# A change to a kernel

A Trainium2 kernel in Tile. Each change is traced through the code before it is run; then its result is given, and at the end why.

## The inputs

From the reference program:

~~~python
D_MODEL = 1024
BATCH = 1
SEQ = 1024
DEPTH = 1
RET_HEADS = 4
RET_HEAD_DIM = 128
RET_WIDTH = RET_HEADS * RET_HEAD_DIM
RET_CHUNK = 128
ROPE_BASE = 10000.0
SGU_GROUPS = 4
SGU_GROUP_DIM = 128
SGU_WIDTH = SGU_GROUPS * SGU_GROUP_DIM
SGU_CHUNK = 128
MIX_WIDTH = RET_WIDTH + SGU_WIDTH
PROJ_WIDTH = 4 * RET_WIDTH + 2 * SGU_WIDTH
D_FF = 2816
CONV_WIDTH = 3
EPS = 1e-6
kernel_name = "hymba_style_retention_sgu_convffn"
_first_inputs = setup_inputs
_narrow_inputs = setup_inputs
_drawn_inputs = setup_inputs
def setup_inputs(seed: int = 0) -> dict:
    key = jax.random.key(seed)
    ks = jax.random.split(key, 16)
    f32 = jnp.float32
    nrm = lambda k, shape, scale: jax.random.normal(k, shape, f32) * scale
    return {
        "x": nrm(ks[0], (BATCH, SEQ, D_MODEL), 1.0),
        "mix_norm_g": 1.0 + nrm(ks[1], (DEPTH, D_MODEL), 0.01),
        "w_in": nrm(ks[2], (DEPTH, D_MODEL, PROJ_WIDTH), D_MODEL ** -0.5),
        "ret_norm_g": 1.0 + nrm(ks[3], (DEPTH, RET_WIDTH), 0.01),
        "sgu_ln_g": 1.0 + nrm(ks[4], (DEPTH, SGU_GROUPS, SGU_GROUP_DIM), 0.01),
        "sgu_ln_b": nrm(ks[5], (DEPTH, SGU_GROUPS, SGU_GROUP_DIM), 0.01),
        "sgu_w_s": nrm(ks[6], (DEPTH, SGU_GROUPS, SGU_CHUNK, SGU_CHUNK), SGU_CHUNK ** -0.5),
        "sgu_b_s": 1.0 + nrm(ks[7], (DEPTH, SGU_GROUPS, SGU_CHUNK), 0.01),
        "w_out": nrm(ks[8], (DEPTH, MIX_WIDTH, D_MODEL), MIX_WIDTH ** -0.5),
        "ffn_norm_g": 1.0 + nrm(ks[9], (DEPTH, D_MODEL), 0.01),
        "w_up": nrm(ks[10], (DEPTH, D_MODEL, 2 * D_FF), D_MODEL ** -0.5),
        "conv_w": nrm(ks[11], (DEPTH, CONV_WIDTH, 2 * D_FF), CONV_WIDTH ** -0.5),
        "conv_b": nrm(ks[12], (DEPTH, 2 * D_FF), 0.01),
        "w_down": nrm(ks[13], (DEPTH, D_FF, D_MODEL), D_FF ** -0.5),
        "final_norm_g": 1.0 + nrm(ks[14], (D_MODEL,), 0.01),
    }
def setup_inputs(seed=0):
    import zlib
    import numpy as np
    out = dict(_first_inputs(seed))
    spreads = {}
    factors = {'mix_norm_g': 5.241,
     'ret_norm_g': 8.0,
     'sgu_ln_g': 8.0,
     'sgu_ln_b': 8.0,
     'sgu_b_s': 8.0,
     'ffn_norm_g': 8.0,
     'conv_b': 8.0,
     'final_norm_g': 5.738}
    for name, (base, spread) in spreads.items():
        noise = np.random.default_rng([zlib.crc32(name.encode()), seed]).standard_normal(out[name].shape)
        drawn = base * np.exp(spread * noise) if base else spread * noise
        out[name] = __import__('jax').numpy.asarray(drawn.astype(out[name].dtype))
    for name, factor in factors.items():
        out[name] = (out[name] * factor).astype(out[name].dtype)
    return out
def setup_inputs(seed=0):
    out = dict(_narrow_inputs(seed))
    wider = {'ret_norm_g': 8.2,
     'sgu_ln_g': 11.4,
     'sgu_ln_b': 10.43,
     'sgu_b_s': 8.06,
     'ffn_norm_g': 5.55,
     'conv_b': 5.52,
     'final_norm_g': 6.42}
    for name, times in wider.items():
        mean = out[name].mean()
        out[name] = (mean + times * (out[name] - mean)).astype(out[name].dtype)
    return out
def setup_inputs(seed=0):
    import zlib
    import numpy as np
    out = dict(_drawn_inputs(seed))
    spreads = {}
    factors = {}
    for name, (base, spread) in spreads.items():
        noise = np.random.default_rng([zlib.crc32(name.encode()), seed]).standard_normal(out[name].shape)
        drawn = base * np.exp(spread * noise) if base else spread * noise
        out[name] = __import__('jax').numpy.asarray(drawn.astype(out[name].dtype))
    for name, factor in factors.items():
        out[name] = (out[name] * factor).astype(out[name].dtype)
    return out
~~~

## The kernel

This version passes the check below. Parts that the changes do not touch are left out, as marked.

~~~python
import math
from contextlib import ExitStack
import numpy as np
import concourse.bass as bass
import concourse.tile as tile
from concourse import mybir
from concourse._compat import with_exitstack
F32 = mybir.dt.float32
F32R = mybir.dt.float32r
AF = mybir.ActivationFunctionType
ALU = mybir.AluOpType
P = 128
D = 1024
S = 1024
KT = D // P
NCH = S // P
NH = 4
NG = 4
FF = 2816
FT = FF // P
HALF = 512
EPS = 1e-6
PAIR = (P, 2, HALF)
KH = FT // 2
NB = 4 * KH
def host_constants():
    f = np.float32
    half = P // 2
    inv = np.power(10000.0, -np.arange(half) / half).astype(f)
    ang = (np.arange(S, dtype=f)[:, None] * inv[None, :]).astype(f)
    cos, sin = np.cos(ang).astype(f), np.sin(ang).astype(f)
    cosT = np.concatenate([cos.T, cos.T], 0)
    sinT = np.concatenate([sin.T, -sin.T], 0)
    lg = np.log(f(1.0) - np.power(f(2.0), f(-5.0) - np.arange(NH, dtype=f))).astype(f)
    pos = np.arange(P, dtype=f)
    diff = pos[None, :] - pos[:, None]
    scale = f(P ** -0.5)
    dm = np.where(diff[None] >= 0, np.exp(lg[:, None, None] * np.maximum(diff, f(0))[None]), f(0)).astype(f)
    maskT = (dm * scale).transpose(1, 0, 2)
    kdec = (np.exp(lg[:, None] * (f(P) - f(1) - pos)[None]).astype(f) * scale).T
    qdec = np.exp(lg[:, None] * (pos + f(1))[None]).astype(f)
    cdec = np.exp(lg * f(P)).astype(f)
    tri = (pos[:, None] <= pos[None, :]).astype(f)
    return {
        "mq": np.ascontiguousarray(np.stack([maskT, np.broadcast_to(qdec[None], (P, NH, P))], 2).astype(f)),
        "rope": np.ascontiguousarray(np.stack([cosT, sinT], 1).astype(f)),
        "kdec": np.ascontiguousarray(kdec.astype(f)),
        "tri": tri,
        "ident": np.eye(P, dtype=f),
        "cdec": [float(c) for c in cdec],
    }
HC = host_constants()
VEC = {"g1": (0, 8), "g2": (8, 8), "gf": (16, 8), "gr": (24, 4), "lng": (28, 4), "kdec": (32, 4), "cw": (36, 132), "cb": (168, 44)}
NVEC = 212
@with_exitstack
def decoder_layer(ctx, tc, io, out):
    nc = tc.nc
    cp = ctx.enter_context(tc.tile_pool(name="cp", bufs=1))
    up = ctx.enter_context(tc.tile_pool(name="up", bufs=38))
    hp = ctx.enter_context(tc.tile_pool(name="hp", bufs=4))
    wp = ctx.enter_context(tc.tile_pool(name="wp", bufs=3))
    sp = ctx.enter_context(tc.tile_pool(name="sp", bufs=2))
    pp = ctx.enter_context(tc.tile_pool(name="pp", bufs=4, space=bass.MemoryType.PSUM))
    dp = ctx.enter_context(tc.tile_pool(name="dp", bufs=1, space=bass.MemoryType.DRAM))
    def U(name, dt=F32, shape=(P, 1024)):
        return up.tile(list(shape), dt, tag="u", name=name)
    def H(name, shape=(P, 512)):
        return hp.tile(list(shape), F32, tag="h", name=name)
    def A(name):
        return pp.tile([P, HALF], F32, tag="acc", name=name, bufs=5)
    def M(name, shape=(P, 512)):
        return pp.tile(list(shape), F32, tag="sm", name=name, bufs=3)
    def W(name):
        return wp.tile([P, 8, P], F32, tag="w", name=name, bufs=4)
    vec = cp.tile([P, NVEC], F32, name="vec")
    ident = cp.tile([P, P], F32, name="ident")
    ones = cp.tile([P, P], F32, name="ones")
    tri = cp.tile([P, P], F32, name="tri")
    epst = cp.tile([P, 1], F32, name="epst")
    mhalf = cp.tile([P, 8], F32, name="mhalf")
    rc1 = cp.tile([P, 8], F32, name="rc1")
    def V(key, j=None):
        o, n = VEC[key]
        return vec[:, o:o + n] if j is None else vec[:, o + j:o + j + 1]
    ng1 = cp.tile([P, 8], F32, name="ng1")
    hs = lambda t, h: t[:, h * HALF:(h + 1) * HALF]
    cut = lambda n: slice(n * P, (n + 1) * P)
    def split_w(src, name, tile=None, eng=None):
        n = src.shape[1]
        if tile:
            wh, wl = tile(name + "h"), tile(name + "l")
        else:
            wh = wp.tile([P, 8, P], F32R, tag="wh", name=name + "h")
            wl = wp.tile([P, 8, P], F32R, tag="wl", name=name + "l")
        nc.scalar.activation(wh[:, :n], src, AF.Copy)
        (eng or nc.vector).tensor_tensor(wl[:, :n], src, wh[:, :n].bitcast(F32), ALU.subtract)
        return wh, wl
    def split_dma(src, name):
        h, l = [wp.tile([P, 8, P], F32R, tag=f"w{x}", name=name + x) for x in "hl"]
        nc.gpsimd.dma_start(h, src)
        nc.scalar.activation(l, h.bitcast(F32), AF.Copy, scale=-1.0)
        nc.gpsimd.dma_start(l, src, accum_op=ALU.add)
        return h, l
    def load_w(src, name, n=KT, tile=None):
        w = W(name)
        nc.sync.dma_start(w[:, :n], src)
        return split_w(w[:, :n], name, tile)
    def split(src, name):
        h, l = U(name + "h", F32R, src.shape), U(name + "l", F32R, src.shape)
        nc.scalar.activation(h, src, AF.Copy)
        nc.vector.tensor_tensor(l, src, h.bitcast(F32), ALU.subtract)
        return h, l
    def mm(ps, w, r):
        wh, wl = w
        n = len(r)
        for k in range(n):
            rh, rl = r[k]
            for t, (a, b) in enumerate(((wh, rh), (wh, rl), (wl, rh))):
                a = a[k] if isinstance(a, list) else a[:, k]
                nc.tensor.matmul(ps, a, b, start=(k == 0 and t == 0), stop=(k == n - 1 and t == 2))
    def product(ps, w, r, start, part=None):
        wh, wl = w
        n = len(r)
        todo = [(wh, k, b) for k in range(n) for b in r[k]] + [(wl, k, r[k][0]) for k in range(n)]
        for i, (a, k, b) in list(enumerate(todo))[part or slice(None)]:
            nc.tensor.matmul(ps, a[:, k], b, start=(start and i == 0), stop=(i == 3 * n - 1), skip_group_check=not start)
    def UW(name):
        return U(name, F32, (P, 8, P))
    class Unit:
        def __init__(u, ws, R, name, tile=W, kh=4):
            u.wa, u.wb = ws
            u.kh = kh
            u.a = [u.wa[:, o:o + kh] for o in (0, kh)] if not isinstance(u.wa, list) else u.wa
            u.R, u.name, u.tile = R, name, tile
        def sub(u, o, a, b, op=ALU.subtract, eng=None):
            (eng or nc.vector).tensor_tensor(o, a, b, op)
        def prep(u, src, key, eng=None):
            h, l = split_w(src, u.name + key, eng=eng)
            return [(h[:, o:o + u.kh], l[:, o:o + u.kh]) for o in range(0, src.shape[1], u.kh)]
        def prep_a(u, eng=None):
            u.La = u.prep(u.wa, "a", eng)
        def sums_s(u, eng=None):
            k = u.kh
            u.s = s = u.tile(u.name + "s")[:, :2 * k]
            u.sub(s[:, :k], u.wb[:, :k], u.wb[:, k:], ALU.add, eng)
            u.sub(s[:, k:], s[:, :k], u.a[0], eng=eng)
        def split_s(u):
            u.Ls = u.prep(u.s, "b")
        def prep_s(u):
            u.sums_s()
            u.split_s()
        def sums_t(u, eng=None):
            k = u.kh
            u.t = t = u.tile(u.name + "t")[:, :2 * k]
            u.sub(t[:, k:], u.s[:, k:], u.a[1], eng=eng)
            u.sub(t[:, :k], u.a[0], u.wb[:, :k], eng=eng)
        def split_t(u):
            u.Lt = u.prep(u.t, "c")
        def prep_t(u):
            u.sums_t()
            u.split_t()
        def prep_b(u):
            u.Lb = u.prep(u.wb[:, u.kh:], "d")[0]
        def m1(u, bank=A):
            u.X = bank(u.name + "X")
            product(u.X, u.La[0], u.R["R11"], True)
        def n1(u):
            u.s1 = H(u.name + "p1")
            nc.scalar.activation(u.s1, u.X, AF.Copy)
        def m2(u):
            u.Z = A(u.name + "Z")
            product(u.Z, u.La[1], u.R["R21"], True)
        def n2(u):
            u.ra = U(u.name + "ra")
            u.sub(hs(u.ra, 0), u.Z, u.s1, ALU.add)
        def m5(u):
            u.Y = A(u.name + "Y")
            product(u.Y, u.Ls[0], u.R["T1"], True)
        def n5(u):
            u.s5 = H(u.name + "p5")
            nc.scalar.activation(u.s5, u.Y, AF.Copy, scale=-1.0)
        def m6(u):
            product(u.X, u.Ls[1], u.R["T2"], False)
        def n6(u):
            u.s6 = H(u.name + "p6")
            nc.scalar.activation(u.s6, u.X, AF.Copy)
        def m3(u):
            product(u.Y, u.Lt[1], u.R["R22"], False)
        def n3(u):
            u.sub(hs(u.ra, 1), u.s6, u.Y)
        def m7(u):
            product(u.X, u.Lt[0], u.R["T3"], False)
        def n7(u):
            u.rb = U(u.name + "rb")
            u.sub(hs(u.rb, 1), u.X, u.s5, ALU.add)
        def m4(u):
            product(u.X, u.Lb, u.R["T4"], False)
        def n4(u):
            nc.scalar.activation(hs(u.rb, 0), u.X, AF.Copy)
        def p(u, i, *k):
            getattr(u, f"m{i}")(*k)
            getattr(u, f"n{i}")()
    def load_pair(srcs, name, tile=W):
        ws = [tile(f"{name}w{j}")[:, :src.shape[1]] for j, src in enumerate(srcs)]
        for w, src in zip(ws, srcs):
            nc.sync.dma_start(w, src)
        return ws
    def finish(u):
        u.prep_s()
        u.p(5)
        u.p(6)
        u.prep_t()
        u.p(3)
        u.p(7)
        u.prep_b()
        u.p(4)
        return u.ra, u.rb
    def unit(srcs, R, name):
        u = Unit(load_pair(srcs, name), R, name)
        if name[0] == "u":
            h, l = split_dma(srcs[0], name + "a")
            u.La = [(h[:, o:o + 4], l[:, o:o + 4]) for o in (0, 4)]
        else:
            u.prep_a()
        u.p(1)
        u.p(2)
        return finish(u)
    def block(R, key, parts):
        R[key] = []
        for j, p in enumerate(parts):
            h, l = split(p, f"{key}{j}")
            R[key] += [(h[:, m], l[:, m]) for m in range(p.shape[1])]
    def sub2(eng, o, a, b):
        for j in range(2):
            eng.tensor_tensor(o[j], a[j], b[j], ALU.subtract)
    def both(us, *names):
        for n in names:
            for u in us:
                u.p(n) if isinstance(n, int) else getattr(u, n)()
    wk = [H(f"wk0{j}", (P, 4, P)) for j in range(2)]
    wq, wsv = W("wq0"), W("wsv0")
    wv, wg = UW("wv0"), UW("wg0")
    raw = [[U(f"x{half}{j}", F32, PAIR) for j in range(4)] for half in range(2)]
    r11, r21, r12, r22 = raw[0][:2], raw[0][2:], raw[1][:2], raw[1][2:]
    nc.vector.memset(ones, 1.0)
    nc.vector.memset(epst, EPS)
    nc.vector.memset(mhalf, -0.5)
    with tc.manual_schedule(engines={mybir.EngineType.SP}):
        def ldx(half, j):
            nc.sync.dma_start(raw[half][j], io["xT"][:, 2 * j:2 * j + 2, half * HALF:(half + 1) * HALF])
        nc.sync.dma_start(vec, io["vec"])
        nc.sync.dma_start(wk[0], io["w_in"][:, 4, :4])
        ldx(0, 0)
        ldx(0, 1)
        nc.sync.dma_start(wk[1], io["w_in"][:, 4, 4:])
        nc.sync.dma_start(wv, io["w_in"][:, 8])
        ldx(0, 2)
        ldx(0, 3)
        nc.sync.dma_start(wsv, io["w_in"][:, 20])
        ldx(1, 0)
        ldx(1, 1)
        nc.sync.dma_start(wq, io["w_in"][:, 0])
        ldx(1, 2)
        ldx(1, 3)
        nc.sync.dma_start(wg, io["w_in"][:, 12])
    R = {k: [] for k in ("R11", "R21", "T1", "T2", "R22", "T3", "T4")}
    def hi_lo(key, t, j=None):
        h, l = [U(f"{key}{len(R[key])}{i}", F32R, PAIR) for i in "hl"]
        if j is None:
            nc.scalar.activation(h, t, AF.Copy)
            nc.vector.tensor_tensor(l, t, h.bitcast(F32), ALU.subtract)
        else:
            for m in range(2):
                nc.scalar.activation(h[:, m], t[:, m], AF.Identity, scale=V("g1", 2 * j + m))
            for m in range(2):
                nc.vector.scalar_tensor_tensor(l[:, m], t[:, m], V("g1", 2 * j + m), h[:, m].bitcast(F32), ALU.mult, ALU.subtract)
        R[key] += [(h[:, m], l[:, m]) for m in range(2)]
    def cast_dma(key, t):
        h, l = [U(f"{key}{len(R[key])}{i}", F32R, PAIR) for i in "hl"]
        nc.gpsimd.dma_start(h, t)
        R[key] += [(h[:, m], l[:, m]) for m in range(2)]
        return h, l, t
    def negated(h, l, *_):
        nc.scalar.activation(l, h.bitcast(F32), AF.Copy, scale=-1.0)
    def add_dma(h, l, t):
        nc.gpsimd.dma_start(l, t, accum_op=ALU.add)
    def gain(t, j, key="g1"):
        g = (V("g1") if key == "g1" else ng1)[:, 2 * j:2 * j + 2]
        for m in range(2):
            nc.scalar.activation(t[:, m], t[:, m], AF.Identity, scale=g[:, m:m + 1])
    def combine(o, x, j, y, op=ALU.subtract):
        for m in range(2):
            nc.vector.scalar_tensor_tensor(o[:, m], x[:, m], V("g1", 2 * j + m), y[:, m], ALU.mult, op)
    a0, b0 = us = [Unit([wk, wq], R, "A0"), Unit([wv, wg], R, "B0", UW)]
    g0 = Unit([wsv, None], R, "G0")
    def split_a(u, j):
        h, l = split_w(u.a[j], f"{u.name}a{j}")
        u.La += [(h, l)]
    xn = []
    ss1 = sp.tile([P, 8], F32, tag="ss", name="ss1")
    def load_xn(a, b):
        for n in range(a, b):
            xn.append(U(f"xn{n}"))
            nc.sync.dma_start(xn[n], io["xN"][:, n])
    def squares(a, b):
        for n in range(a, b):
            nc.scalar.activation(xn[n], xn[n], AF.Square, accum_out=ss1[:, n:n + 1])
    def part(u, key, i, src):
        if key not in u.parts:
            u.parts[key] = [wp.tile([P, 8, P], F32R, tag=f"w{x}", name=u.name + key + x) for x in "hl"]
        o = slice(4 * i, 4 * i + 4)
        h, l = [t[:, o] for t in u.parts[key]]
        nc.scalar.activation(h, src[:, o], AF.Copy)
        return lambda: nc.vector.tensor_tensor(l, src[:, o], h.bitcast(F32), ALU.subtract)
    def halves_of(u, key):
        h, l = u.parts[key]
        return [(h[:, o:o + 4], l[:, o:o + 4]) for o in (0, 4)]
    def s_part(u, i):
        if not i:
            u.s = u.tile(u.name + "s")
            u.sub(u.s[:, :4], u.wb[:, :4], u.wb[:, 4:], ALU.add)
        else:
            u.sub(u.s[:, 4:], u.s[:, :4], u.a[0])
        return part(u, "b", i, u.s)
    def t_part(u, i):
        if i:
            u.t = u.tile(u.name + "t")
            u.sub(u.t[:, 4:], u.s[:, 4:], u.a[1])
        else:
            u.sub(u.t[:, :4], u.a[0], u.wb[:, :4])
        return part(u, "c", i, u.t)
    for u in (a0, b0, g0):
        u.parts = {}
    with tc.manual_schedule(engines={mybir.EngineType.PE, mybir.EngineType.DVE, mybir.EngineType.Activation, mybir.EngineType.Pool}):
        a0.La = []
        split_a(a0, 0)
        hi_lo("R11", r11[0], 0)
        hi_lo("R11", r11[1], 1)
        a0.m1()
        split_a(a0, 1)
        b0.prep_a()
        b0.m1()
        hi_lo("R21", r21[0], 2)
        nc.vector.tensor_scalar(ng1, V("g1"), -1.0, None, ALU.mult)
        a0.n1()
        hi_lo("R21", r21[1], 3)
        a0.m2()
        g0.prep_a()
        b0.n1()
        b0.m2()
        gain(r12[0], 0, "-")
        combine(r11[0], r11[0], 0, r12[0], ALU.add)
        a0.n2()
        gain(r12[1], 1, "-")
        g0.m1(M)
        hi_lo("T1", r11[0])
        combine(r11[1], r11[1], 1, r12[1], ALU.add)
        gain(r22[0], 2)
        b0.n2()
        nc.gpsimd.dma_start(r12[0], r22[0], accum_op=ALU.add)
        r22d = [cast_dma("R22", r22[0])]
        hi_lo_h = U("T12h", F32R, PAIR), U("T12l", F32R, PAIR)
        nc.scalar.activation(hi_lo_h[0], r11[1], AF.Copy)
        f = s_part(a0, 0)
        nc.vector.tensor_tensor(hi_lo_h[1], r11[1], hi_lo_h[0].bitcast(F32), ALU.subtract)
        R["T1"] += [(hi_lo_h[0][:, m], hi_lo_h[1][:, m]) for m in range(2)]
        f()
        gain(r22[1], 3)
        g0.n1()
        g0.m2()
        f = s_part(b0, 0)
        f()
        nc.gpsimd.dma_start(r12[1], r22[1], accum_op=ALU.add)
        r22d.append(cast_dma("R22", r22[1]))
        a0.Ls = halves_of(a0, "b")
        b0.Ls = halves_of(b0, "b")
        a0.m5()
        b0.m5()
        T2c = lambda j: nc.vector.tensor_tensor(r11[j], r22[j], r11[j], ALU.add)
        T2c(0)
        t = [[U(f"T2{j}{i}", F32R, PAIR) for i in "hl"] for j in range(2)]
        T2h = lambda j: nc.scalar.activation(t[j][0], r11[j], AF.Copy)
        T2l = lambda j: nc.vector.tensor_tensor(t[j][1], r11[j], t[j][0].bitcast(F32), ALU.subtract)
        R["T2"] = [(h[:, m], l[:, m]) for h, l in t for m in range(2)]
        T2h(0)
        f = s_part(a0, 1)
        a0.n5()
        T2c(1)
        T2h(1)
        negated(*r22d[0])
        negated(*r22d[1])
        T2l(0)
        T2l(1)
        f()
        a0.m6()
        t3d = [cast_dma("T3", r12[j]) for j in range(2)]
        f = s_part(b0, 1)
        h = t_part(a0, 1)
        b0.n5()
        f()
        h()
        b0.m6()
        f = t_part(b0, 1)
        for x in r22d:
            add_dma(*x)
        f()
        g0.n2()
        a0.n6()
        for x in t3d:
            negated(*x)
        for x in t3d:
            add_dma(*x)
        a0.Lt = halves_of(a0, "c")
        b0.Lt = halves_of(b0, "c")
        f = t_part(a0, 0)
        h = t_part(b0, 0)
        f()
        h()
        b0.n6()
        a0.m3()
        b0.m3()
        g0.wb = W("G0w1")
        nc.sync.dma_start(g0.wb, io["w_in"][:, 16])
        combine(r21[0], r21[0], 2, r11[0])
        hi_lo("T4", r21[0])
        a0.n3()
        combine(r21[1], r21[1], 3, r11[1])
        b0.n3()
        hi_lo("T4", r21[1])
        a0.prep_b()
        a0.m7()
        b0.m7()
        a0.n7()
        b0.prep_b()
        f = s_part(g0, 0)
        a0.m4()
        h = s_part(g0, 1)
        f()
        h()
        b0.n7()
        load_xn(0, 4)
        f = t_part(g0, 1)
        b0.m4()
        f()
        f = t_part(g0, 0)
        f()
        squares(0, 2)
        a0.n4()
        g0.Ls, g0.Lt = halves_of(g0, "b"), halves_of(g0, "c")
        g0.m5()
        squares(2, 3)
        load_xn(4, NCH)
        b0.n4()
        g0.m6()
        g0.n5()
        squares(3, 4)
        g0.prep_b()
        g0.n6()
        g0.m3()
        squares(4, 6)
        g0.n3()
        squares(6, NCH)
    rope = [U("cosR"), U("sinR")]
    nc.sync.dma_start(ident, io["ident"])
    for j in range(2):
        nc.sync.dma_start(rope[j], io["rope"][:, j])
    nc.sync.dma_start(tri, io["tri"])
    early = [(u.ra, u.rb) for u in us]
    def rstd_columns(ss, width, name):
        n = ss.shape[1]
        ms = sp.tile([P, 8], F32, tag="ms", name=name + "ms")
        nc.vector.tensor_scalar(ms[:, :n], ss, 1.0 / width, EPS, ALU.mult, ALU.add)
        rc = sp.tile([P, 8], F32, tag="rc", name=name + "rc")
        nc.gpsimd.tensor_tensor(rc[:, :n], ms[:, :n], mhalf[:, :n], ALU.pow)
        return rc
    nc.vector.tensor_copy(rc1, rstd_columns(ss1, D, "r1"))
    rb1 = U("rb1")
    dg = U("dg", F32, (P, 8, P))
    nc.vector.tensor_tensor(dg, ident.unsqueeze(1).to_broadcast([P, 8, P]), rc1.unsqueeze(2).to_broadcast([P, 8, P]), ALU.mult)
    for half in range(2):
        ps = M(f"r1bc{half}")
        nc.tensor.matmul(ps, ones, dg[:, half * 4:(half + 1) * 4], start=True, stop=True)
        nc.scalar.activation(hs(rb1, half), ps, AF.Copy)
    for j in range(2):
        nc.vector.tensor_tensor(rope[j], rope[j], rb1, ALU.mult)
    mixd = dp.tile([P, 8, S], F32, name="mixd")
    chunks = lambda t: t.rearrange("p (n c) -> p n c", c=P)
    def rotate(t, b):
        nc.vector.tensor_tensor(b[0:64], t[64:128], rope[1][64:128], ALU.mult)
        nc.vector.tensor_tensor(b[64:128], t[0:64], rope[1][0:64], ALU.mult)
        nc.vector.tensor_tensor(t, t, rope[0], ALU.mult)
        nc.gpsimd.tensor_tensor(t, t, b, ALU.add)
    def small4(name, f, n=4):
        ps = M(name, (P, 4, P))
        for j in range(n):
            f(ps[:, j], j)
        return ps
    def mixed(half):
        cols = slice(half * HALF, (half + 1) * HALF)
        rows = [(0, 2), (4, 6), (2, 3), (6, 7)]
        ld = [U(f"mr{half}{a}", F32, (P, b - a, HALF)) for a, b in rows]
        for t, (a, b) in zip(ld, rows):
            nc.sync.dma_start(t, mixd[:, a:b, cols])
        res = []
        for t, (a, b) in zip(ld, rows):
            hi, lo = split(t, f"mx{half}{a}")
            res += [(hi[:, m], lo[:, m]) for m in range(b - a)]
        return res
    MIX = [0, 1, 4, 5, 2, 6, 3, 7]
    for h in range(NH):
        hc = sp.tile([P, 4, P], F32, tag="hc", name=f"hc{h}")
        nc.sync.dma_start(hc[:, 0:2], io["mq"][:, h])
        kT, qT = early[0] if h == 0 else unit([io["w_in"][:, 4 + h], io["w_in"][:, h]], R, f"A{h}")
        kn, sT = U(f"kn{h}", F32, (P, 8, P)), U(f"sT{h}", F32, (P, 8, P))
        rotate(kT, kn.rearrange("p a b -> p (a b)"))
        rotate(qT, sT.rearrange("p a b -> p (a b)"))
        for half in range(2):
            pk = small4(f"pk{h}{half}", lambda o, j: nc.tensor.transpose(o, kT[:, cut(half * 4 + j)], ident))
            nc.scalar.activation(kn[:, half * 4:half * 4 + 4], pk, AF.Identity, scale=V("kdec", h))
        for half in range(2):
            ps = small4(f"pS{h}{half}", lambda o, j: nc.tensor.matmul(o, kT[:, cut(half * 4 + j)], qT[:, cut(half * 4 + j)], start=True, stop=True))
            nc.vector.tensor_tensor(sT[:, half * 4:half * 4 + 4], ps, hc[:, 0].unsqueeze(1).to_broadcast([P, 4, P]), ALU.mult)
        qd = chunks(qT)
        nc.gpsimd.tensor_tensor(qd, qd, hc[:, 1].unsqueeze(1).to_broadcast([P, 8, P]), ALU.mult)
        vT, sg = early[1] if h == 0 else unit([io["w_in"][:, 8 + h], io["w_in"][:, 12 + h]], R, f"B{h}")
        v = chunks(vT)
        pv = [small4(f"pv{h}{half}", lambda o, j: nc.tensor.transpose(o, vT[:, cut(half * 4 + j)], ident)) for half in range(2)]
        for half in range(2):
            nc.vector.tensor_tensor(v[:, half * 4:half * 4 + 4], pv[half], rc1[:, half * 4:half * 4 + 4].unsqueeze(2).to_broadcast([P, 4, P]), ALU.mult)
        nc.vector.tensor_tensor(sg, sg, rb1, ALU.mult)
        nc.scalar.activation(sg, sg, AF.Silu)
        pkv = [small4(f"pkv{h}{half}", lambda o, j: nc.tensor.matmul(o, kn[:, half * 4 + j], v[:, half * 4 + j], start=True, stop=True), 4 - half) for half in range(2)]
        st = kn
        for n in range(NCH - 1):
            src = pkv[n // 4][:, n % 4]
            if n == 0:
                nc.vector.tensor_copy(st[:, 0], src)
            else:
                nc.vector.scalar_tensor_tensor(st[:, n], st[:, n - 1], HC["cdec"][h], src, ALU.mult, ALU.add)
        ss = sp.tile([P, 8], F32, tag="ss", name=f"oss{h}")
        def attend(n):
            def f(o, j):
                nc.tensor.matmul(o, sT[:, n + j], v[:, n + j], start=True, stop=(n + j == 0))
                if n + j:
                    nc.tensor.matmul(o, qd[:, n + j], st[:, n + j - 1], start=False, stop=True)
            return f
        pos = [small4(f"po{h}{half}", attend(half * 4)) for half in range(2)]
        for half, po in enumerate(pos):
            lo = half * 4
            on = sT[:, lo:lo + 4]
            for j in range(4):
                nc.scalar.activation(on[:, j], po[:, j], AF.Square, accum_out=ss[:, lo + j:lo + j + 1])
            rc = rstd_columns(ss[:, lo:lo + 4], P, f"o{h}{half}")
            nc.vector.tensor_tensor(on, po, rc[:, :4].unsqueeze(2).to_broadcast([P, 4, P]), ALU.mult)
            pt = small4(f"pt{h}{half}", lambda o, j: nc.tensor.transpose(o, on[:, j], ident))
            nc.vector.scalar_tensor_tensor(hs(sg, half), pt.rearrange("p a b -> p (a b)"), V("gr", h), hs(sg, half), ALU.mult, ALU.mult)
        if h < NH - 1:
            nc.sync.dma_start(mixd[:, h], sg)
        g = h
        ws, cb = hc[:, 2], hc[:, 3]
        nc.sync.dma_start(ws, io["wsT"][:, g])
        nc.gpsimd.tensor_tensor(ws, ws, tri, ALU.mult)
        lb = sp.tile([P, P], F32, tag="lb", name=f"lb{g}", bufs=1)
        nc.sync.dma_start(lb, io["lnb"][g].partition_broadcast(P))
        nc.sync.dma_start(cb, io["bs"][g].partition_broadcast(P))
        pc = M(f"pc{g}", (P, P))
        nc.tensor.matmul(pc, lb, ws, start=True, stop=True)
        nc.vector.tensor_tensor(cb, pc, cb, ALU.add)
        if g:
            svT, u = unit([io["w_in"][:, 20 + g], io["w_in"][:, 16 + g]], R, f"G{g}")
        else:
            g0.p(7)
            g0.p(4)
            svT, u = g0.ra, g0.rb
        if g == NG - 1:
            mx = [mixed(0), None]
            direct = [split(sg, "mx3")]
        nc.vector.tensor_tensor(u, u, rb1, ALU.mult)
        nc.scalar.activation(u, u, AF.Gelu)
        sv = chunks(svT)
        pt = [small4(f"psv{g}{half}", lambda o, j: nc.tensor.transpose(o, svT[:, cut(half * 4 + j)], ident)) for half in range(2)]
        bst = sp.tile([P, 8, 6], F32, tag="bst", name=f"bst{g}")
        mv = sp.tile([P, 8, 2], F32, tag="mv", name=f"mv{g}")
        for n in range(NCH):
            nc.scalar.activation(sv[:, n], pt[n // 4][:, n % 4], AF.Gelu, scale=rc1[:, n:n + 1])
        for n in range(NCH):
            nc.vector.bn_stats(bst[:, n], sv[:, n])
            nc.vector.bn_aggr(mv[:, n], bst[:, n])
        rv = rstd_columns(mv[:, :, 1], 1.0, f"v{g}")
        for n in range(NCH):
            nc.vector.tensor_scalar(sv[:, n], sv[:, n], mv[:, n, 0:1], rv[:, n:n + 1], ALU.subtract, ALU.mult)
        if g == NG - 1:
            mx[1] = mixed(1)
        pm = [small4(f"pmx{g}{half}", lambda o, j: nc.tensor.matmul(o, sv[:, half * 4 + j], ws, start=True, stop=True)) for half in range(2)]
        for half in range(2):
            m = sv[:, half * 4:half * 4 + 4]
            nc.vector.scalar_tensor_tensor(m, pm[half], V("lng", g), cb.unsqueeze(1).to_broadcast([P, 4, P]), ALU.mult, ALU.add)
            (nc.gpsimd if g < NG - 1 else nc.vector).tensor_tensor(hs(u, half), hs(svT, half), hs(u, half), ALU.mult)
        if g < NG - 1:
            nc.sync.dma_start(mixd[:, 4 + g], u)
    class Norm:
        def __init__(u, parts, name):
            u.parts, u.name, u.n = parts, name, parts[0].shape[1]
        def columns(u):
# ... lines 605 to 609 left out
            rc = sp.tile([P, 8], F32, tag="rc", name=u.name + "rc")
            if len(u.parts) > 1:
                nc.vector.reduce_sum(rc[:, :nb], pc.rearrange("p (a b) -> p b a", b=nb), axis=mybir.AxisListType.X)
                pc = rc[:, :nb]
            nc.scalar.activation(rc[:, :nb], pc, AF.Sqrt, scale=1.0 / D, bias=epst)
            nc.vector.reciprocal(rc[:, :nb], rc[:, :nb])
            u.dg = H(u.name + "dg")[:, :u.n].rearrange("p (a b) -> p a b", b=P)
            nc.vector.tensor_tensor(u.dg, ident.unsqueeze(1).to_broadcast([P, nb, P]), rc[:, :nb].unsqueeze(2).to_broadcast([P, nb, P]), ALU.mult)
        def spread(u):
            u.rs = M(u.name)[:, :u.n]
            nc.tensor.matmul(u.rs, ones, u.dg, start=True, stop=True)
            return u.rs
    x2d = dp.tile([P, 8, S], F32, name="x2d")
    direct.append(split(u, "mx7"))
    for half in range(2):
        mx[half] += [tuple(hs(t, half) for t in d) for d in direct]
    R = {}
# ... lines 627 to 629 left out
    KEEP = (0, 1, 4, 5, 6, 7)
    ORDER = [6, 7, 4, 5, 2, 3]
    Ur = lambda name: U(name, F32R, (P, 8, P))
    class Out:
        def __init__(u, th, n):
            u.th, u.n, u.cols = th, n, slice(th * HALF, (th + 1) * HALF)
            u.w = wo.pop(n) if n in wo else load_w(io["w_out"][:, n], f"wo{th}{n}", tile=Ur if th == 0 and n in KEEP[2:] else None)
            if th == 0 and n in KEEP:
                wo[n] = u.w
            if n % 2 == 0:
                t = U(f"xr{th}{n}", F32, PAIR)
                nc.sync.dma_start(t, io["xT"][:, n:n + 2, u.cols])
                xr[th][n // 2] = t
        def product(u):
            u.ps = A(f"po{u.th}{u.n}")
            mm(u.ps, [[t[:, k] for k in MIX] for t in u.w], mx[u.th])
        def residual(u):
            u.y = xr[u.th][u.n // 2][:, u.n % 2]
            nc.vector.tensor_tensor(u.y, u.ps, u.y, ALU.add)
            if u.n % 2:
                nc.sync.dma_start(x2d[:, u.n - 1:u.n + 1, u.cols], xr[u.th][u.n // 2])
        def square(u):
            u.sq = sqs[u.th] if u.n == 0 else H(f"xq{u.th}{u.n}")
            nc.scalar.activation(u.sq, u.y, AF.Square)
        def add(u):
            if u.n:
                nc.vector.tensor_tensor(sqs[u.th], sqs[u.th], u.sq, ALU.add)
        def all(u):
            for f in (u.product, u.residual, u.square, u.add):
                f()
    def prescaled(th):
        return [U(f"nx{th}{j}", F32, PAIR) for j in range(4)]
    def prescale(nx, th, n):
        nc.scalar.activation(nx[n // 2][:, n % 2], xr[th][n // 2][:, n % 2], AF.Identity, scale=V("g2", n))
    def scale(eng, t, rs):
        eng.tensor_tensor(t, t, rs.unsqueeze(1).to_broadcast(list(PAIR)), ALU.mult)
    for th, n in [(0, 0), (0, 1), (1, 0), (1, 1)]:
        Out(th, n).all()
# ... lines 668 to 678 left out
    for t in nx0:
        scale(nc.vector, t, rs)
    r11, r21 = nx0[:2], nx0[2:]
    block(R, "R11", r11)
# ... lines 683 to 697 left out
    r12, r22 = nx1[:2], nx1[2:]
    o1, o2 = outs[-2:]
    def sub(o, a, b):
        nc.vector.tensor_tensor(o, a, b, ALU.subtract)
    def block_of(key, parts):
        R[key] = []
        for j, t in enumerate(parts):
            h, l = split(t, f"{key}{j}")
            R[key] += [(h[:, m], l[:, m]) for m in range(2)]
# ... lines 707 to 762 left out
    BLK = {k: i for i, k in enumerate(("R11", "R21", "R22", "T1", "T3", "T4", "T2"))}
    gbs = [dp.tile([P, 7, n, HALF], F32, name=f"gb{n}") for n in (KH - 1, 1)]
    halves = lambda t: t.rearrange("p (a b) -> p a b", b=HALF)
    class Taps:
        def __init__(u, r, i):
            u.r, u.i = r, i
        def last(u):
            u.t = U(f"cv{u.i}")
            nc.scalar.activation(u.t, u.r, AF.Identity, scale=V("cw", 88 + u.i), bias=V("cb", u.i))
        def tap(u, d):
            nc.vector.scalar_tensor_tensor(u.t[:, d:], u.r[:, :S - d], V("cw", 88 - 44 * d + u.i), u.t[:, d:], ALU.mult, ALU.add)
        def all(u):
            u.last()
            u.tap(1)
            u.tap(2)
            return u.t
    def silu(t):
        nc.scalar.activation(t, t, AF.Silu)
    def gate(i, a, b, eng=None):
        (eng or nc.vector).tensor_tensor(a, a, b, ALU.mult)
        g[i] = halves(a)
    g = {}
    def conv(ra, rb, i):
        a = Taps(ra, i).all()
        silu(a)
        gate(i, a, Taps(rb, FT + i).all())
    def blocks_of(j):
        e, o = g.pop(2 * j), g.pop(2 * j + 1)
        gb, j = gbs[j // (KH - 1)], j % (KH - 1)
        nc.gpsimd.dma_start(gb[:, 0, j], e[:, 0])
        nc.gpsimd.dma_start(gb[:, 1:3, j], o)
        for x, y, z in ((e[:, 0], e[:, 1], e[:, 0]), (e[:, 1], o[:, 1], e[:, 1]), (o[:, 1], o[:, 1], e[:, 0]), (o[:, 0], o[:, 0], o[:, 1])):
            nc.gpsimd.tensor_tensor(x, y, z, ALU.subtract)
        nc.gpsimd.dma_start(gb[:, 3:5, j], e)
        nc.gpsimd.dma_start(gb[:, 5:7, j], o)
    class Up(Unit):
        def __init__(u, i):
            u.i = i
            super().__init__(load_pair([io["w_up"][:, j] for j in (i, FT + i)], f"u{i}"), R, f"u{i}")
            u.prep_a()
    KEY = {1: "R11", 2: "R21", 5: "T1", 6: "T2", 7: "T3", 4: "T4", 3: "R22"}
    SEQ = [2, 1, 5, 6, 3, 7, 4]
    wd = io["w_down"]
    a1, a2, b1, b2 = [wd[:, i, j] for i in range(2) for j in range(2)]
    SRC = {1: [a1], 2: [a2], 4: [b2], 5: [b1, b2], 6: [a1], 3: [a2], 7: [a1, b1]}
# ... lines 808 to 823 left out
    def last_act(i, x):
        e = U(f"g{i}e", F32R, PAIR)
        nc.scalar.activation(e[:, 0], x, AF.Copy)
        nc.vector.tensor_tensor(e[:, 1], x, e[:, 0].bitcast(F32), ALU.subtract)
        act[i].append((e[:, 0], e[:, 1]))
    def load_wt(i, t):
        lo, n = 8 * t, min(8, NB - 8 * t)
# ... lines 831 to 853 left out
    def load_x2(n):
        x2[n] = U(f"x2{n}")
        nc.sync.dma_start(x2[n], x2d[:, n])
    def down(ps, i, p, start, ks, stop, cols=slice(0, HALF)):
        first = start
        todo = [(k, s) for k in ks for s in range(2)] + [(k, 2) for k in ks]
        for n, (k, s) in enumerate(todo):
            w, r = wts[i][p * KH + k], act[i][k]
            nc.tensor.matmul(ps, w[s // 2], r[s % 2][:, cols], start=first, stop=stop and n == len(todo) - 1, skip_group_check=True)
            first = False
    def acc(n, half, ps):
        o = hs(x2[n], half)
        nc.vector.tensor_tensor(o, ps, o, ALU.add)
    PREP = {2: [(load_act, j) for j in range(5)]}
# ... lines 868 to 871 left out
    def prep(i, n):
        for f, j in PREP[i][:n]:
            f(i, j)
        PREP[i] = PREP[i][n:]
    todo = [*early, finish(u2)]
    done = 0
    def conv_next():
        nonlocal done
        conv(*todo[done], done)
        if done % 2:
            blocks_of(done // 2)
        done += 1
    for i in range(3, FT - 2):
        todo.append(unit([io["w_up"][:, i], io["w_up"][:, FT + i]], R, f"u{i}"))
        while len(todo) - done > max(0, 3 - (i - 3) // 3):
            conv_next()
# ... lines 888 to 918 left out
    last_act(2, o[:, 0])
    last1 = U("g1e", F32R, PAIR)
    nc.scalar.activation(last1[:, 0], e[:, 0], AF.Copy)
    nc.vector.tensor_tensor(last1[:, 1], e[:, 0], last1[:, 0].bitcast(F32), ALU.subtract)
    blocks_of(KH - 1)
    sq = U("sq3")
    class Block:
        def __init__(u, b0, nb):
            u.blk, u.nb, u.key, u.n, u.t = slice(b0, b0 + nb), nb, b0, 0, None
        def square(u, n, add=True):
            u.t = H(f"x3q{u.key}{n}")[:, :u.nb] if u.n else sq[:, u.blk]
            nc.scalar.activation(u.t, x2[n][:, u.blk], AF.Square)
            if add and u.n:
                nc.vector.tensor_tensor(sq[:, u.blk], sq[:, u.blk], u.t, ALU.add)
            u.n += 1
        def norm(u, last=False):
            u.nr = Norm([sq[:, u.blk]] + [u.t] * last, f"r3{u.key}")
            u.nr.columns()
        def store(u, n):
            y = x2[n][:, u.blk]
            nc.vector.scalar_tensor_tensor(y, y, V("gf", n), u.nr.rs, ALU.mult, ALU.mult)
            nc.sync.dma_start(out[:, n, u.blk], y)
    ba, bb, bc = Block(HALF, HALF), Block(0, 256), Block(256, 256)
    X = [None] * 4
    Z = [M(f"dZ{p}") for p in range(3)] + [A("dZ3")]
# ... lines 944 to 946 left out
    for p in range(4):
        down(Z[p], 2, p, False, [KH - 1], True)
        if p:
            load_x2(2 * p + 2) if p < 3 else None
        acc(2 * p, 0, Z[p])
    prep(1, 20)
    act[1].append((last1[:, 0], last1[:, 1]))
    for i, nxt in zip(SEQ[1:-1], SEQ[2:]):
        for p in range(4):
# ... lines 956 to 971 left out
    with tc.manual_schedule(engines={mybir.EngineType.PE, mybir.EngineType.DVE, mybir.EngineType.Activation}):
        def squares(b, ns):
            return [lambda n=n: b.square(n) for n in ns]
        def stores(b, ns):
            return [lambda n=n: b.store(n) for n in ns]
        todo = [squares(ba, (1, 3)), squares(ba, (5, 7)), [ba.norm], [lambda: ba.nr.spread()] + stores(ba, range(2)),
                stores(ba, range(2, 6)), [bb.norm] + stores(ba, range(6, 8)), [lambda: bb.nr.spread()] + stores(bb, range(8)), []]
        for k in range(8):
# ... lines 980 to 983 left out
            y = x2[2 * p + 1][:, b.blk]
            nc.vector.tensor_tensor(y, ps, y, ALU.add)
            b.square(2 * p + 1, k < 7)
            for f in todo[k]:
# ... lines 988 to 991 left out
            bc.store(n)
def kernel(**inputs):
    import concourse.bacc as bacc
    from concourse.bass_utils import run_bass_kernel_spmd
    a = {k: np.asarray(v) for k, v in inputs.items()}
    c = np.ascontiguousarray
    def cols(w, kt):
        j = w.shape[1] // P
        return c(w.reshape(kt, P, j, P).transpose(1, 2, 0, 3))
    def per_part(v):
        return v.reshape(-1, P).T
    x = a["x"][0]
    vec = np.concatenate([
        per_part(a["mix_norm_g"][0]), per_part(a["ffn_norm_g"][0]), per_part(a["final_norm_g"]),
        per_part(a["ret_norm_g"][0]), per_part(a["sgu_ln_g"][0]), HC["kdec"],
        per_part(a["conv_w"][0]), per_part(a["conv_b"][0])], axis=1)
    arrays = {
        "xT": c(x.T.reshape(KT, P, S).transpose(1, 0, 2)),
        "xN": c(x.reshape(NCH, P, D).transpose(1, 0, 2)),
        "w_in": cols(a["w_in"][0], KT),
        "w_out": cols(a["w_out"][0], KT),
        "w_up": cols(a["w_up"][0], KT),
        "w_down": c(cols(a["w_down"][0], FT).reshape(P, 4, 2, FT // 2, 2, P).transpose(0, 2, 4, 1, 3, 5).reshape(P, 2, 2, NB, P)),
        "vec": c(vec),
        "wsT": c(a["sgu_w_s"][0].transpose(2, 0, 1)),
        "lnb": c(a["sgu_ln_b"][0]),
        "bs": c(a["sgu_b_s"][0]),
        **{k: HC[k] for k in ("rope", "mq", "tri", "ident")},
    }
    nc = bacc.Bacc("TRN2", target_bir_lowering=False, num_devices=1)
    io = {k: nc.dram_tensor(f"in_{k}", v.shape, F32, kind="ExternalInput").ap() for k, v in arrays.items()}
    out = nc.dram_tensor("out_0", (P, KT, S), F32, kind="ExternalOutput").ap()
    with tile.TileContext(nc, schedule_with_timeline_sim=True) as tc:
        decoder_layer(tc, io, out)
    r = run_bass_kernel_spmd(nc, [{f"in_{k}": v for k, v in arrays.items()}], core_ids=[0])
    o = r.results[0]["out_0"]
    return c(o.transpose(2, 1, 0).reshape(1, S, D))
~~~

## The check

Each version is built for the chip and then run in the instruction-level simulator with its race detector on. The run must end, and the outputs must be finite and agree with the reference within bounds. A version can fail by a data race, a semaphore race, a deadlock, NaN or inf, wrong values, a read of memory that it has not written, or a refusal by the build. The simulator fills memory that was never written with NaN and refuses most reads of bytes that still belong to an earlier tile. Tile gives a tile its slot at its first write; tiles of one tag take their slots in the order in which the code first writes them, while other ready work may be reordered; a deadlock over slots is found when the kernel is built.

## Change 1, to the kernel above

~~~diff
--- before.py
+++ after.py
@@ -30,19 +30,20 @@
     ang = (np.arange(S, dtype=f)[:, None] * inv[None, :]).astype(f)
     cos, sin = np.cos(ang).astype(f), np.sin(ang).astype(f)
     cosT = np.concatenate([cos.T, cos.T], 0)
-    sinT = np.concatenate([sin.T, -sin.T], 0)
+    sinT = np.concatenate([-sin.T, sin.T], 0)
     lg = np.log(f(1.0) - np.power(f(2.0), f(-5.0) - np.arange(NH, dtype=f))).astype(f)
     pos = np.arange(P, dtype=f)
     diff = pos[None, :] - pos[:, None]
     scale = f(P ** -0.5)
-    dm = np.where(diff[None] >= 0, np.exp(lg[:, None, None] * np.maximum(diff, f(0))[None]), f(0)).astype(f)
+    dm = np.where(diff[None] >= 0, np.exp(-lg[:, None, None] * (pos + f(1))[None, :, None]), f(0)).astype(f)
     maskT = (dm * scale).transpose(1, 0, 2)
     kdec = (np.exp(lg[:, None] * (f(P) - f(1) - pos)[None]).astype(f) * scale).T
-    qdec = np.exp(lg[:, None] * (pos + f(1))[None]).astype(f)
+    qdec = np.exp(lg[:, None] * (pos + f(1))[None]).astype(f).T
     cdec = np.exp(lg * f(P)).astype(f)
     tri = (pos[:, None] <= pos[None, :]).astype(f)
     return {
-        "mq": np.ascontiguousarray(np.stack([maskT, np.broadcast_to(qdec[None], (P, NH, P))], 2).astype(f)),
+        "mask": np.ascontiguousarray(maskT.astype(f)),
+        "qdec": np.ascontiguousarray(np.concatenate([qdec, qdec * qdec / f(P)], 1).astype(f)),
         "rope": np.ascontiguousarray(np.stack([cosT, sinT], 1).astype(f)),
         "kdec": np.ascontiguousarray(kdec.astype(f)),
         "tri": tri,
@@ -50,8 +51,8 @@
         "cdec": [float(c) for c in cdec],
     }
 HC = host_constants()
-VEC = {"g1": (0, 8), "g2": (8, 8), "gf": (16, 8), "gr": (24, 4), "lng": (28, 4), "kdec": (32, 4), "cw": (36, 132), "cb": (168, 44)}
-NVEC = 212
+VEC = {"g1": (0, 8), "g2": (8, 8), "gf": (16, 8), "gr": (24, 4), "lng": (28, 4), "kdec": (32, 4), "cw": (36, 132), "cb": (168, 44), "qdec": (212, 4), "qd2": (216, 4)}
+NVEC = 220
 @with_exitstack
 def decoder_layer(ctx, tc, io, out):
     nc = tc.nc
@@ -358,7 +359,6 @@
         gain(r22[0], 2)
         b0.n2()
         nc.gpsimd.dma_start(r12[0], r22[0], accum_op=ALU.add)
-        r22d = [cast_dma("R22", r22[0])]
         hi_lo_h = U("T12h", F32R, PAIR), U("T12l", F32R, PAIR)
         nc.scalar.activation(hi_lo_h[0], r11[1], AF.Copy)
         f = s_part(a0, 0)
@@ -371,11 +371,15 @@
         f = s_part(b0, 0)
         f()
         nc.gpsimd.dma_start(r12[1], r22[1], accum_op=ALU.add)
-        r22d.append(cast_dma("R22", r22[1]))
+        t3d = [cast_dma("T3", r12[j]) for j in range(2)]
         a0.Ls = halves_of(a0, "b")
         b0.Ls = halves_of(b0, "b")
         a0.m5()
         b0.m5()
+        r22d = [(*[U(f"R22{j}{i}", F32R, PAIR) for i in "hl"], r22[j]) for j in range(2)]
+        R["R22"] = [(h[:, m], l[:, m]) for h, l, _ in r22d for m in range(2)]
+        for h, _, t in r22d:
+            nc.scalar.activation(h, t, AF.Copy)
         T2c = lambda j: nc.vector.tensor_tensor(r11[j], r22[j], r11[j], ALU.add)
         T2c(0)
         t = [[U(f"T2{j}{i}", F32R, PAIR) for i in "hl"] for j in range(2)]
@@ -393,7 +397,6 @@
         T2l(1)
         f()
         a0.m6()
-        t3d = [cast_dma("T3", r12[j]) for j in range(2)]
         f = s_part(b0, 1)
         h = t_part(a0, 1)
         b0.n5()
@@ -404,29 +407,29 @@
         for x in r22d:
             add_dma(*x)
         f()
-        g0.n2()
-        a0.n6()
         for x in t3d:
             negated(*x)
         for x in t3d:
             add_dma(*x)
+        f = t_part(a0, 0)
         a0.Lt = halves_of(a0, "c")
+        a0.n6()
+        h = t_part(b0, 0)
         b0.Lt = halves_of(b0, "c")
-        f = t_part(a0, 0)
-        h = t_part(b0, 0)
+        combine(r21[0], r21[0], 2, r11[0])
         f()
-        h()
         b0.n6()
         a0.m3()
         b0.m3()
         g0.wb = W("G0w1")
         nc.sync.dma_start(g0.wb, io["w_in"][:, 16])
-        combine(r21[0], r21[0], 2, r11[0])
         hi_lo("T4", r21[0])
+        combine(r21[1], r21[1], 3, r11[1])
+        h()
         a0.n3()
-        combine(r21[1], r21[1], 3, r11[1])
+        hi_lo("T4", r21[1])
         b0.n3()
-        hi_lo("T4", r21[1])
+        g0.n2()
         a0.prep_b()
         a0.m7()
         b0.m7()
@@ -466,14 +469,14 @@
         nc.sync.dma_start(rope[j], io["rope"][:, j])
     nc.sync.dma_start(tri, io["tri"])
     early = [(u.ra, u.rb) for u in us]
-    def rstd_columns(ss, width, name):
+    def rstd_columns(ss, scale, name):
         n = ss.shape[1]
         ms = sp.tile([P, 8], F32, tag="ms", name=name + "ms")
-        nc.vector.tensor_scalar(ms[:, :n], ss, 1.0 / width, EPS, ALU.mult, ALU.add)
+        nc.vector.tensor_scalar(ms[:, :n], ss, scale, EPS, ALU.mult, ALU.add)
         rc = sp.tile([P, 8], F32, tag="rc", name=name + "rc")
         nc.gpsimd.tensor_tensor(rc[:, :n], ms[:, :n], mhalf[:, :n], ALU.pow)
         return rc
-    nc.vector.tensor_copy(rc1, rstd_columns(ss1, D, "r1"))
+    nc.vector.tensor_copy(rc1, rstd_columns(ss1, 1.0 / D, "r1"))
     rb1 = U("rb1")
     dg = U("dg", F32, (P, 8, P))
     nc.vector.tensor_tensor(dg, ident.unsqueeze(1).to_broadcast([P, 8, P]), rc1.unsqueeze(2).to_broadcast([P, 8, P]), ALU.mult)
@@ -486,10 +489,11 @@
     mixd = dp.tile([P, 8, S], F32, name="mixd")
     chunks = lambda t: t.rearrange("p (n c) -> p n c", c=P)
     def rotate(t, b):
-        nc.vector.tensor_tensor(b[0:64], t[64:128], rope[1][64:128], ALU.mult)
-        nc.vector.tensor_tensor(b[64:128], t[0:64], rope[1][0:64], ALU.mult)
+        for o in (0, 64):
+            nc.sync.dma_start(b[o:o + 64], t[64 - o:128 - o])
         nc.vector.tensor_tensor(t, t, rope[0], ALU.mult)
-        nc.gpsimd.tensor_tensor(t, t, b, ALU.add)
+        nc.vector.tensor_tensor(b, b, rope[1], ALU.mult)
+        nc.vector.tensor_tensor(t, t, b, ALU.add)
     def small4(name, f, n=4):
         ps = M(name, (P, 4, P))
         for j in range(n):
@@ -509,7 +513,7 @@
     MIX = [0, 1, 4, 5, 2, 6, 3, 7]
     for h in range(NH):
         hc = sp.tile([P, 4, P], F32, tag="hc", name=f"hc{h}")
-        nc.sync.dma_start(hc[:, 0:2], io["mq"][:, h])
+        nc.sync.dma_start(hc[:, 0], io["mask"][:, h])
         kT, qT = early[0] if h == 0 else unit([io["w_in"][:, 4 + h], io["w_in"][:, h]], R, f"A{h}")
         kn, sT = U(f"kn{h}", F32, (P, 8, P)), U(f"sT{h}", F32, (P, 8, P))
         rotate(kT, kn.rearrange("p a b -> p (a b)"))
@@ -521,7 +525,6 @@
             ps = small4(f"pS{h}{half}", lambda o, j: nc.tensor.matmul(o, kT[:, cut(half * 4 + j)], qT[:, cut(half * 4 + j)], start=True, stop=True))
             nc.vector.tensor_tensor(sT[:, half * 4:half * 4 + 4], ps, hc[:, 0].unsqueeze(1).to_broadcast([P, 4, P]), ALU.mult)
         qd = chunks(qT)
-        nc.gpsimd.tensor_tensor(qd, qd, hc[:, 1].unsqueeze(1).to_broadcast([P, 8, P]), ALU.mult)
         vT, sg = early[1] if h == 0 else unit([io["w_in"][:, 8 + h], io["w_in"][:, 12 + h]], R, f"B{h}")
         v = chunks(vT)
         pv = [small4(f"pv{h}{half}", lambda o, j: nc.tensor.transpose(o, vT[:, cut(half * 4 + j)], ident)) for half in range(2)]
@@ -550,8 +553,8 @@
             on = sT[:, lo:lo + 4]
             for j in range(4):
                 nc.scalar.activation(on[:, j], po[:, j], AF.Square, accum_out=ss[:, lo + j:lo + j + 1])
-            rc = rstd_columns(ss[:, lo:lo + 4], P, f"o{h}{half}")
-            nc.vector.tensor_tensor(on, po, rc[:, :4].unsqueeze(2).to_broadcast([P, 4, P]), ALU.mult)
+            rc = rstd_columns(ss[:, lo:lo + 4], V("qd2", h), f"o{h}{half}")
+            nc.vector.scalar_tensor_tensor(on, po, V("qdec", h), rc[:, :4].unsqueeze(2).to_broadcast([P, 4, P]), ALU.mult, ALU.mult)
             pt = small4(f"pt{h}{half}", lambda o, j: nc.tensor.transpose(o, on[:, j], ident))
             nc.vector.scalar_tensor_tensor(hs(sg, half), pt.rearrange("p a b -> p (a b)"), V("gr", h), hs(sg, half), ALU.mult, ALU.mult)
         if h < NH - 1:
@@ -1004,7 +1007,7 @@
     vec = np.concatenate([
         per_part(a["mix_norm_g"][0]), per_part(a["ffn_norm_g"][0]), per_part(a["final_norm_g"]),
         per_part(a["ret_norm_g"][0]), per_part(a["sgu_ln_g"][0]), HC["kdec"],
-        per_part(a["conv_w"][0]), per_part(a["conv_b"][0])], axis=1)
+        per_part(a["conv_w"][0]), per_part(a["conv_b"][0]), HC["qdec"]], axis=1)
     arrays = {
         "xT": c(x.T.reshape(KT, P, S).transpose(1, 0, 2)),
         "xN": c(x.reshape(NCH, P, D).transpose(1, 0, 2)),
@@ -1016,7 +1019,7 @@
         "wsT": c(a["sgu_w_s"][0].transpose(2, 0, 1)),
         "lnb": c(a["sgu_ln_b"][0]),
         "bs": c(a["sgu_b_s"][0]),
-        **{k: HC[k] for k in ("rope", "mq", "tri", "ident")},
+        **{k: HC[k] for k in ("rope", "mask", "tri", "ident")},
     }
     nc = bacc.Bacc("TRN2", target_bir_lowering=False, num_devices=1)
     io = {k: nc.dram_tensor(f"in_{k}", v.shape, F32, kind="ExternalInput").ap() for k, v in arrays.items()}
~~~

### Trace

1. The diff, in order.
- `host_constants`: the sign halves of `sinT` swap, `dm` gets a key-only decay, `qdec` is transposed, `mq` becomes `mask` plus `qdec` columns.
- `VEC`/`NVEC`: columns 212 to 219 are added to `vec`.
- Manual block, first part: the R22 casts leave Pool for ACT and move after `b0.m5()`. The T3 casts move earlier (tag `u`).
- Manual block, second part: `g0.n2()` moves from before `a0.n6()` to after `b0.n3()`. `t_part(a0, 0)` moves before `a0.n6()`. The `combine`, `h()` and `hi_lo("T4", ...)` calls are reshuffled (tags `u`, `h`, `acc`).
- `rstd_columns`: takes a scale, a number or a `[P,1]` column.
- `rotate`: two SBUF-to-SBUF DMAs fill `b`, then DVE multiplies and adds.
- Head loop: `hc[:, 0]` comes from `mask`, the Pool multiply of `qd` goes, and `on` is formed with `V("qdec", h)`.
- `kernel`: `HC["qdec"]` is appended and `mask` replaces `mq`.

2. Does the new mask keep the algebra? `diff[k, q] = q - k`. The new value is exp(-lg·(k+1)), shape (4,128,1), and `np.where` spreads it over q. Times g^(q+1) it gives g^(q-k), the old value. Head 0 at k = 127 is about e^4.06 = 58, so it stays finite.
`attend` computes `sT[:, n + j]` transposed times `v`, so output partitions are q. The cross term now uses undecayed `qT`. The common factor g^(q+1) is therefore per partition, as `V("qdec", h)` has it.

3. Does the norm follow? `ss` holds sums of squares without decay. The scale `qdec * qdec / 128` gives the true mean square before EPS, and `on = po * qdec * rc` is then correct. Other callers pass `1.0 / D` and `1.0`, the same factors as before. Operands of the new `scalar_tensor_tensor` are one PSUM tensor, one SBUF pointer scalar and one SBUF tensor. The Trainium skill (PSUM page) allows one PSUM tensor input, so this is legal.

4. Column count: 8+8+8+4+4+4+132+44 = 212, plus 8 = 220, equal to `NVEC`. `qd2` starts at 216, where the second half of the concatenation starts. `nc.sync.dma_start(vec, io["vec"])` fills it before any use.

5. Rope. Old: `b[0:64] = t[64:128] * rope[1][64:128]`, the factor being -sin. New: the DMA puts `t[64:128]` into `b[0:64]`, and `rope[1][0:64]` is now -sin. The upper half gets `t[0:64]` times +sin. Both agree with the old result. The in-place `t * rope[0]` must follow the DMA reads; that is a tracked WAR on the tile `t`, and the read of `b` is a tracked RAW.

6. Tag `u`, 38 slots, through the manual block. `wv`, `wg` and 8 raws make 10; R11 and R21 make 18; A0ra 19; T1[0] 21; B0ra 22; T12h/l 24; B0s 25; T3h two, 27; R22h two, 29; T2h two, 31; R22l two, 33; T2l two, 35; B0t 36; T3l two, 38. No release was needed so far. T4[0] needs two more. `r22[0]` and `r22[1]` go with `add_dma` on `r22d`, and B0s with `t_part(b0, 1)`, all earlier in the code. Tag `u` does not stall here.

7. Tag `acc`, 5 banks. Does the late `g0.n2()` starve PE? First writes: A0X, B0X, A0Z, B0Z, G0Z (G0X is in `sm`), then A0Y on A0Z's bank after `a0.n2()` and B0Y on B0Z's after `b0.n2()`. Live: A0X, B0X, G0Z, A0Y, B0Y, exactly 5. The next one is G0Y in `g0.m5()`, after `g0.n2()`. The banks suffice.

8. Tag `h`, 4 slots (`hp` has bufs=4). First writes in code order are wk00, wk01, A0p1, B0p1, G0p1, A0p5, B0p5, A0p6, B0p6.
- wk00 and wk01 (DMA), A0p1 and B0p1 (`n1`): 4 live.
- G0p1 in `g0.n1()`: A0p1 is freed by `a0.n2()`, earlier. After `b0.n2()` live are wk00, wk01, G0p1.
- A0p5 in `a0.n5()`: 4 live.
- B0p5 in `b0.n5()`: `h = t_part(a0, 1)` just before reads `u.a[1]`, wk01's last use. Live: wk00, G0p1, A0p5, B0p5.
- A0p6 in `a0.n6()`: the moved `f = t_part(a0, 0)` reads wk00 for the last time, through `u.sub(u.t[:, :4], u.a[0], u.wb[:, :4])`. Live: G0p1, A0p5, B0p5, A0p6.
- B0p6 in `b0.n6()`: one of those four has to go.

9. Who frees one of the four?
- G0p1: read by `g0.n2()`, `u.sub(hs(u.ra, 0), u.Z, u.s1, ALU.add)`, DVE, now after `b0.n3()`.
- A0p5 and B0p5: read by `a0.n7()` and `b0.n7()`, DVE, later still.
- A0p6: read by `a0.n3()`, `u.sub(hs(u.ra, 1), u.s6, u.Y)`, DVE, after `h()`.
The earliest candidate is `a0.n3()`. Being later in the code is not in itself fatal, since it is on another engine. Can DVE reach it while ACT stands at `b0.n6()`?

10. DVE order after `f()`: the low part inside `hi_lo("T4", r21[0])`, then `combine(r21[1], ...)`, then `h()`, then `a0.n3()`. The low part is `nc.vector.tensor_tensor(l, t, h.bitcast(F32), ALU.subtract)`. It needs `h` from `nc.scalar.activation(h, t, AF.Copy)`, an ACT instruction written after `b0.n6()`. The block is `manual_schedule` over PE, DVE, Activation and Pool, so ACT keeps code order, and its queue is strict FIFO by the Trainium skill (TensorE page, queue depths).
The cycle:
- ACT `b0.n6()` waits for an `h` slot, at the earliest from DVE `a0.n3()`.
- DVE `a0.n3()` stands behind the T4 low part.
- The T4 low part waits for the T4 high part on ACT.
- The T4 high part stands behind `b0.n6()`.
PE cannot help: `a0.m3()` can finish, but it frees no `h` slot.

11. Did the earlier version have this cycle? There `g0.n2()` stood before `a0.n6()` and freed G0p1 for A0p6, and `f = t_part(a0, 0)` before `b0.n6()` freed wk00 for B0p6. Both slots came from DVE work that needed nothing later on ACT. The move removed exactly one of these two releases. A missed reader or an extra `H` would not loosen the count: the only `H` calls here are `wk`, `n1`, `n5` and `n6`.

12. Remaining places. R22 high parts are now written by ACT before `negated(*r22d[0])`, and `add_dma` adds `r22[j]` afterwards, so the bytes are written before use. T3 casts read `r12[j]` after both accumulating DMAs in code order, tracked on the tiles. `hc[:, 1]` is neither written nor read any more. Left-out lines inside `columns`, `load_act` and `load_wt` come after this block and do not bear on it.

13. Weighing. The arithmetic of the decay, norm and rope changes is consistent. The slot cycle over tag `h` at B0p6 rests only on printed lines and fixed engine orders, and it should be met while the kernel is built, before any value is computed. The forecast is a deadlock over the four `h` slots: `b0.n6()` against `a0.n3()` through `hi_lo("T4", r21[0])`.

Verdict before the run: it deadlocks (chance of passing: 4 in 100).

### Result

The version deadlocked.

~~~text
DeadlockException: Deadlock detected!
Tile lb1_1198 (needed by I-1199, InstDMACopy from kernel.py::567) is waiting for a slot of tag 'lb' of pool 'sp' (bufs=1); all of that tag's slots are held by lb0_731.
Tile hc2_1394 (needed by I-1395, InstDMACopy from kernel.py::516) is waiting for a slot of tag 'hc' of pool 'sp' (bufs=2); all of that tag's slots are held by hc0_612, hc1_829.
Tile B0p6_395 (needed by I-396, InstActivation from kernel.py::187) is waiting for a slot of tag 'h' of pool 'hp' (bufs=4); all of that tag's slots are held by A0p5_330, A0p6_388, B0p5_358, G0p1_262.
If the tiles on a line above must be live at the same time, raise bufs= for their tag or give some of them another tag.
  line 1027, in kernel: with tile.TileContext(nc, schedule_with_timeline_sim=True) as tc:
~~~

## Why change 1 failed

Another version passed the same check. Against the failing version:

~~~diff
--- before.py
+++ after.py
@@ -418,6 +418,7 @@
         b0.Lt = halves_of(b0, "c")
         combine(r21[0], r21[0], 2, r11[0])
         f()
+        g0.n2()
         b0.n6()
         a0.m3()
         b0.m3()
@@ -429,7 +430,6 @@
         a0.n3()
         hi_lo("T4", r21[1])
         b0.n3()
-        g0.n2()
         a0.prep_b()
         a0.m7()
         b0.m7()
~~~

The message names the pair. `B0p6` needs a slot of tag `h` (bufs=4), and `A0p5`, `A0p6`, `B0p5` and `G0p1` hold all four. `B0p6` is first written by ACT in `b0.n6()`.

`G0p1` is freed by `g0.n2()`, `A0p6` by `a0.n3()`, and the other two by `a0.n7()` and `b0.n7()`. All four are DVE work written after the low part of `hi_lo("T4", r21[0])`. That low part needs the ACT copy of the same call, and ACT has this copy behind `b0.n6()`. Inside `manual_schedule` each listed engine keeps code order, so the cycle closes. The `lb1` and `hc2` waits are likely consequences, as they belong to the later head loop.

Change 1 moved `g0.n2()` from before `a0.n6()` to after `b0.n3()`. In the passing kernel it freed `G0p1`, and `t_part(a0, 0)` freed `wk[0]`, both before `b0.n6()`.

The repair puts `g0.n2()` between `f()` and `b0.n6()` and deletes the late call. There the DVE work ahead of it, `combine(r21[0], ...)` and `f()`, needs only ACT work written before `b0.n6()`. The order itself is cured; nothing is silenced. The rule comes from the printed code and the slot message.

On a chip. The build stops while the instructions are being ordered, so no program exists and nothing reaches a chip.

The trace in hindsight. Steps 8 to 10 decided it. The recount of `h` gives `G0p1`, `A0p5`, `B0p5` and `A0p6` live at `B0p6`, exactly the holders in the message, and step 10 follows the loop through the T4 high and low parts. Step 11 rightly names the lost release. The sums of step 4 (220 columns) and step 6 (38 slots) recount the same.

The repaired version leaves the mask, norm, rope and cast edits of steps 2 to 5 and 12 untouched and passes, which settles those doubts for the simulator. No second fault was named. The steps did not lean on left-out lines.

To carry over. When a call that is the last reader of a slot-limited tile moves later in a manually ordered block, count the live tiles of that tag at each first write between its old and its new place. Then check that some release can run without work queued behind that write on its own engine.
